# A change to a kernel

A Trainium2 kernel in Tile. Each change is traced through the code before it is run; then its result is given, and at the end why.

## The inputs

From the reference program:

~~~python
D_MODEL = 1024
BATCH = 1
SEQ = 256
DEPTH = 2
DEC_BATCH = 8
DEC_SEQ = 16
PAST_LEN = 128
CHUNK = 64
Q_BLOCK = 128
N_EVEN = (DEPTH + 1) // 2
N_ODD = DEPTH // 2
EPS = 1e-5
ROPE_THETA = 10000.0
N_MOD = 9
D_FF = ((8 * D_MODEL // 3 + 127) // 128) * 128
A_HEAD_DIM = 64
A_HEADS = D_MODEL // (4 * A_HEAD_DIM)
A_V_DIM = 2 * A_HEAD_DIM
A_SCALE = A_HEAD_DIM ** -0.5
MLA_HEADS = D_MODEL // 256
MLA_NOPE = 128
MLA_ROPE = 64
MLA_V = 128
MLA_Q_RANK = 3 * D_MODEL // 8
MLA_KV_RANK = D_MODEL // 4
MLA_SCALE = (MLA_NOPE + MLA_ROPE) ** -0.5
AB_IN = 2 * A_HEADS * 2 * A_HEAD_DIM + A_HEADS * A_V_DIM + MLA_Q_RANK + MLA_KV_RANK + MLA_ROPE
AB_OUT = A_HEADS * A_V_DIM + MLA_HEADS * MLA_V
C_HEAD_DIM = 64
C_HEADS = D_MODEL // C_HEAD_DIM
C_SCALE = C_HEAD_DIM ** -0.5
C_PAST_CHUNKS = 8
C_BAND_PAST = C_PAST_CHUNKS * CHUNK
C_BAND = C_BAND_PAST + CHUNK
REL_CLIP = 128
kernel_name = 'hybrid_streaming_encoder_step'
~~~

The reference program's inputs, by name, type and shape:

~~~text
x_prompt: float32 [1, 256, 1024]
x_sample: float32 [8, 16, 1024]
cache_a_k: float32 [1, 8, 128, 4, 2, 64]
cache_a_v: float32 [1, 8, 128, 4, 128]
cache_mla_latent: float32 [1, 8, 128, 256]
cache_mla_krope: float32 [1, 8, 128, 64]
cache_c_k: float32 [1, 8, 128, 16, 64]
cache_c_v: float32 [1, 8, 128, 16, 64]
c_prompt: float32 [1, 1024]
c_sample: float32 [8, 1024]
ada_w: float32 [2, 1024, 9216]
ada_b: float32 [2, 9216]
norm_g: float32 [2, 3, 1024]
ffn_w_in: float32 [2, 2, 1024, 5632]
ffn_w_out: float32 [2, 2, 2816, 1024]
ab_w_in: float32 [1, 1024, 2240]
a_lambda: float32 [1, 4, 64]
a_subln_g: float32 [1, 128]
mla_q_norm_g: float32 [1, 384]
mla_w_uq: float32 [1, 384, 768]
mla_kv_norm_g: float32 [1, 256]
mla_w_ukv: float32 [1, 256, 1024]
ab_w_out: float32 [1, 1024, 1024]
c_w_in: float32 [1, 1024, 3072]
c_rel_bias: float32 [1, 16, 257]
c_w_out: float32 [1, 1024, 1024]
final_norm_g: float32 [1024]
~~~

## The kernel

This version passes the check below. Parts that the changes do not touch are left out, as marked.

~~~python
import math
from contextlib import ExitStack
import concourse.bass as bass
import concourse.tile as tile
from concourse import mybir
from concourse._compat import with_exitstack
F32 = mybir.dt.float32
F32R = mybir.dt.float32r
BF16 = mybir.dt.bfloat16
AF = mybir.ActivationFunctionType
ALU = mybir.AluOpType
AX = mybir.AxisListType
PSUM = bass.MemoryType.PSUM
DRAM = bass.MemoryType.DRAM
D = 1024
KD = 8
NP = 256
NS = 8
LS = 16
NT = 384
# ... lines 21 to 23 left out
LK = PAST + LS
# ... lines 25 to 30 left out
WA, NPA, NSA = 4, 2, 3
WC, NPC, NSC = 4, 2, 3
class Weave:
    def __init__(self, width, ahead=1):
        self.width, self.ahead = width, ahead
        self.queue, self.live, self.done = [], [], set()
        self.turn = 0
        self.left = 0
    def add(self, make, stages, tag=None, need=(), load=None):
        self.queue.append([make, stages, tag, need, load])
        self.left += stages
    def fill(self):
        i = 0
        while len(self.live) < self.width and i < len(self.queue):
            make, stages, tag, need, load = self.queue[i]
            if all(n in self.done for n in need):
                self.queue.pop(i)
                arg = load() if load else None
                self.live.append([make(arg) if load else make(), tag])
# ... lines 50 to 55 left out
    def step(self, n=1):
        for _ in range(n):
# ... lines 58 to 63 left out
            try:
                next(gen)
                self.turn += 1
            except StopIteration:
                self.left += 1
                self.live.pop(self.turn)
                if tag:
                    self.done.add(tag)
    def pace(self, slots):
        self.step(-(-self.left // max(slots, 1)))
    def over(self, slots):
        count = iter(range(slots, 0, -1))
        return lambda: self.pace(next(count, 1))
    def until(self, *tags):
        for tag in tags:
            while tag not in self.done:
# ... lines 80 to 86 left out
def kernel_body(
    ctx: ExitStack, tc: tile.TileContext,
    x_prompt, x_sample, cache_a_k, cache_a_v, cache_mla_latent, cache_mla_krope,
    cache_c_k, cache_c_v, c_prompt, c_sample, ada_w, ada_b, norm_g, ffn_w_in, ffn_w_out,
# ... lines 91 to 94 left out
):
    nc = tc.nc
    pe, act, dve, pool, sp = nc.tensor, nc.scalar, nc.vector, nc.gpsimd, nc.sync
# ... lines 98 to 109 left out
    cst = ctx.enter_context(tc.tile_pool(name="cst", bufs=1))
    hpool = ctx.enter_context(tc.tile_pool(name="hpool", bufs=1))
    rawp = ctx.enter_context(tc.tile_pool(name="rawp", bufs=4))
    unitp = ctx.enter_context(tc.tile_pool(name="unitp", bufs=3))
    adap = ctx.enter_context(tc.tile_pool(name="adap", bufs=4))
    tmp = ctx.enter_context(tc.tile_pool(name="tmp", bufs=2))
    small = ctx.enter_context(tc.tile_pool(name="small", bufs=6))
    psum = ctx.enter_context(tc.tile_pool(name="psum", bufs=8, space=PSUM))
    N_UNITS, N_ADA, N_EXTRA = 3, 4, 4
    PR, SA = slice(0, NP), slice(NP, NT)
    BANKS = {"d": 4, "b": 3, "ada": 1}
    def bank(tag="b"):
        return psum.tile([128, 512], F32, tag=tag, name="bank", bufs=BANKS[tag])
    def seqs(ap):
        return ap.rearrange("p (s j) -> p s j", j=LS)
    ident = cst.tile([128, 128], F32, name="ident")
    act.dma_start(out=ident, in_=ident_in)
    ones = cst.tile([128, 128], F32, name="ones")
    dve.memset(ones, 1.0)
    epst = cst.tile([128, 1], F32, name="epst")
    dve.memset(epst, EPS)
    scT = cst.tile([128, KD, 32], F32, name="scT")
    dve.memset(scT, 0.0)
    adabT = cst.tile([128, 2, 72], F32, name="adabT")
    ngT = cst.tile([128, 56], F32, name="ngT")
    xT = [cst.tile([128, NT], F32, name=f"xT{d}") for d in range(KD)]
    modT = [cst.tile([128, 72, 9], F32, name=f"modT{l}") for l in range(2)]
    class Stream:
# ... lines 138 to 144 stand in the diff
        def dma(self):
            view = self.units[self.nd]
            t = rawp.tile(list(view.shape), F32, tag="raw", name="raw")
            sp.dma_start(out=t, in_=view)
            self.tiles.append(t)
            self.nd += 1
        def split(self):
            src = self.tiles.pop(0)
            h = unitp.tile(src.shape, F32R, tag="wh", name="wh")
            lo = unitp.tile(src.shape, F32R, tag="wl", name="wl")
            act.copy(out=h, in_=src)
            dve.tensor_tensor(out=lo, in0=src, in1=h.bitcast(F32), op=ALU.subtract)
            self.parts[self.ns] = (h, lo)
            self.ns += 1
            while len(self.tiles) < self.depth and self.nd < len(self.units):
                self.dma()
        def ahead(self, held=0):
            while self.ns < min(self.nu - held + N_UNITS, len(self.units)):
                self.split()
        def next(self, held=0):
            self.ahead(held)
            u = self.parts.pop(self.nu)
            self.nu += 1
            return u
    stream = Stream()
    def krows(w):
        return w.rearrange("(k p) f -> p k f", p=128)
    def add_cols(w, c0):
        for k0 in (0, 4):
            stream.add(krows(w)[:, k0:k0 + 4, c0:c0 + 256])
    EARLY = 3
    K_ROWS = ((0, 4), (4, 4), (8, 4), (12, 4), (16, 3), (19, 3))
# ... lines 177 to 185 stand in the diff
        for p in range(3):
            for k0, nk in K_ROWS:
                stream.add(w[:, k0:k0 + nk, p * 256:(p + 1) * 256])
        for d in (6, 7):
            for k0, nk in ((0, 8), (8, 8), (16, 6)):
                stream.add(w[:, k0:k0 + nk, d * 128:(d + 1) * 128])
        if final:
            for k0, nk in K_ROWS:
                stream.add(w[:, k0:k0 + nk, 768:1024])
    def add_tok(w, c0, n):
        for k0 in range(0, KD, 2):
            stream.add(krows(w)[:, k0:k0 + 2, c0:c0 + n])
    def add_out(w, parts):
        for ks in parts:
            for c0 in (0, 512):
                for k0 in ks:
                    stream.add(krows(w)[:, k0:k0 + 2, c0:c0 + 512])
    AB_PARTS = ((4,), (6,), (0, 2))
    C_PARTS = ((0, 2), (4, 6))
    add_ffn(0, 0, EARLY)
    for c0, n in ((1920, 320), (1536, 384), (0, 512), (512, 512), (1024, 512)):
        add_tok(ab_w_in[0], c0, n)
# ... lines 208 to 210 left out
    for t in range(4):
        for part in range(3):
            add_cols(c_w_in[0], part * D + t * 256)
# ... lines 214 to 216 left out
        (wh, wl), (xh, xl) = w, x
# ... lines 218 to 221 left out
    ADA_STEPS, ADA_BATCH = KD + 3, 4
    class Ada:
        def __init__(self):
            self.loads = [(l, m, k) for l, m in ADA for k in range(KD)]
            self.n = 0
            self.tiles = []
# ... lines 228 to 230 left out
        def load(self, pl=None, tag=None):
            l, m, k = self.loads[self.n]
            t = (pl or adap).tile([128, D], F32, tag=tag or "ada", name="ada")
            sp.dma_start(out=t, in_=ada_w[l][k * 128:(k + 1) * 128, m * D:(m + 1) * D])
            self.tiles.append((t, pl))
            self.n += 1
        def ahead(self):
            while self.n < len(self.loads):
                pl = self.extra if self.n // KD <= self.last and self.n % 2 else None
                if sum(p is pl for _, p in self.tiles) >= (N_EXTRA if pl else self.cap):
                    return
                self.load(pl)
        def run(self):
            for l, m in ADA:
                ps, due = None, []
                for k in range(KD):
                    due.append(k)
                    if len(due) >= min(ADA_BATCH, len(self.tiles)) or k == KD - 1:
                        ps = ps or bank("ada")
                        for kk in due:
                            t, _ = self.tiles.pop(0)
                            for g in range(4):
                                pe.matmul(out=ps[32 * g:32 * g + 32, 0:256], lhsT=scT[:, kk, :], rhs=t[:, g * 256:(g + 1) * 256],
                                          start=(kk == 0), stop=(kk == KD - 1), tile_position=(0, 32 * g))
                            self.ahead()
                        due = []
                    yield
                mrow = tmp.tile([128, 256], F32, tag="mrow", name="mrow", bufs=1)
                act.copy(out=mrow, in_=ps[:, 0:256])
                yield
                pt = ps[:, 256:512]
                for b in range(2):
                    pe.transpose(out=pt[:, b * 128:(b + 1) * 128], in_=mrow[:, b * 128:(b + 1) * 128], identity=ident)
                yield
                bias = adabT[:, l, m * 8:m * 8 + 8]
                for b in range(2):
                    dve.tensor_tensor(out=modT[l][:, m * 8:m * 8 + 8, :].rearrange("p (g b) s -> p b g s", b=2)[:, b],
                                      in0=pt[:, b * 128:(b + 1) * 128].rearrange("p (g s) -> p g s", s=32)[:, :, 0:9],
                                      in1=bias.rearrange("p (g b) -> p b g", b=2)[:, b].unsqueeze(2).to_broadcast([128, 4, 9]), op=ALU.add)
                self.finish(l, m, 0, KD)
                yield
        def finish(self, l, m, d, n):
            rows = modT[l][:, m * 8 + d:m * 8 + d + n, :]
            if m in (1, 4, 7):
                c = (l * 3 + m // 3) * 8 + d
                dve.tensor_scalar(out=rows, in0=rows, scalar1=1.0, scalar2=None, op0=ALU.add)
# ... lines 277 to 313 stand in the diff
                    return
                next(self.it)
                self.pos += 1
        def upto(self, l, m):
            self.limit = ADA_STEPS * (ADA.index((l, m)) + 1)
        def until(self, l, m):
            end = ADA_STEPS * (ADA.index((l, m)) + 1)
            self.limit = max(self.limit, end)
            self.step(end - self.pos)
    ada = Ada()
    def rstd_of(ss, n, dim):
        std = small.tile([128, n], F32, tag="std", name="std")
        act.activation(out=std, in_=ss, func=AF.Sqrt, scale=1.0 / dim, bias=epst)
        rs = small.tile([128, n], F32, tag="rstd", name="rstd")
        dve.reciprocal(out=rs, in_=std)
        return rs
    def warm(x):
        act.activation(out=small.tile([128, 1], F32, tag="warm", name="warm"), in_=x[:, NT - 1:NT], func=AF.Sqrt, scale=0.0, bias=epst)
    hT = [[None] * KD, [None] * KD]
    def new_h(d):
        for i in range(2):
            hT[i][d] = hpool.tile([128, NT], F32R, tag=f"h{i}{d}", name=f"h{i}{d}")
    class Norm:
        def __init__(self, l, j):
            self.mod = modT[l] if l is not None else None
# ... lines 339 to 341 left out
            self.xs = {}
        def full(self, d):
            sq = tmp.tile([128, NT], F32, tag="sq", name="sq", bufs=3)
            act.activation(out=sq, in_=xT[d], func=AF.Square)
            if self.acc is None:
                self.acc = tmp.tile([128, NT], F32, tag="acc", name="acc", bufs=1)
# ... lines 348 to 350 left out
            self.scale_s(d)
        def tail(self, d):
            sq = tmp.tile([128, NT], F32, tag="sq", name="sq", bufs=3)
            for tok in (PR, SA):
                act.activation(out=sq[:, tok], in_=xT[d][:, tok], func=AF.Square)
            self.late.append(sq)
            self.scale_s(d)
        def scale_s(self, d):
            if self.mod is not None:
                g1 = self.mod[:, (self.m0 + 1) * 8 + d, 1:9].unsqueeze(2).to_broadcast([128, NS, LS])
                self.xs[d] = tmp.tile([128, 128], F32, tag=f"xs{d}", name="xs", bufs=1)
                dve.tensor_tensor(out=seqs(self.xs[d]), in0=seqs(xT[d][:, SA]), in1=g1, op=ALU.mult)
        def sums(self, blocks):
            ps = bank()
            parts = [self.acc] + self.late
            for i, b in enumerate(blocks):
                for k, sq in enumerate(parts):
                    pe.matmul(out=ps[:, i:i + 1], lhsT=sq[:, b * 128:(b + 1) * 128], rhs=ones[:, 0:1], start=(k == 0), stop=(k == len(parts) - 1))
            return rstd_of(ps[:, 0:len(blocks)], len(blocks), D)
        def spread(self, rs):
            dg = tmp.tile([128, 3, 128], F32, tag="dg", name="dg", bufs=1)
            for b in range(3):
                if b == 2:
                    act.activation(out=dg[:, b, :], in_=ident, func=AF.Copy, scale=rs[:, b:b + 1])
                else:
                    dve.tensor_scalar(out=dg[:, b, :], in0=ident, scalar1=rs[:, b:b + 1], scalar2=None, op0=ALU.mult)
            self.bc = bank()
            pe.matmul(out=self.bc[:, 0:NT], lhsT=ones, rhs=dg.rearrange("p b c -> p (b c)"), start=True, stop=True)
            self.bs = tmp.tile([128, 128], F32, tag="bs", name="bs", bufs=1)
            act.copy(out=self.bs, in_=self.bc[:, SA])
        def h(self, ds=range(KD)):
            for d in ds:
                new_h(d)
                self.h_prompt(d, self.bc)
                self.h_sample(d, self.bs)
        def h_prompt(self, d, bc):
            g1 = self.mod[:, (self.m0 + 1) * 8 + d, 0:1]
            sh = self.mod[:, self.m0 * 8 + d, 0:1]
            u = tmp.tile([128, NP], F32, tag="up", name="up", bufs=2)
            dve.scalar_tensor_tensor(out=u, in0=bc[:, 0:NP], scalar=g1, in1=xT[d][:, PR], op0=ALU.mult, op1=ALU.mult)
            h, lo = hT[0][d][:, PR], hT[1][d][:, PR]
            act.activation(out=h, in_=u, func=AF.Identity, bias=sh, scale=1.0)
            dve.scalar_tensor_tensor(out=lo, in0=u, scalar=sh, in1=h.bitcast(F32), op0=ALU.add, op1=ALU.subtract)
        def h_sample(self, d, bs):
            sh = self.mod[:, self.m0 * 8 + d, 1:9].unsqueeze(2).to_broadcast([128, NS, LS])
            u = tmp.tile([128, 128], F32, tag="us", name="us", bufs=4)
            pool.tensor_tensor(out=u, in0=self.xs[d], in1=bs, op=ALU.mult)
            dve.tensor_tensor(out=seqs(u), in0=seqs(u), in1=sh, op=ALU.add)
            h, lo = hT[0][d][:, SA], hT[1][d][:, SA]
            act.copy(out=h, in_=u)
            pool.tensor_tensor(out=lo, in0=u, in1=h.bitcast(F32), op=ALU.subtract)
        def fill(self):
            pass
    def gate_p(l, mod, d, y):
        x = xT[d][:, PR]
        dve.scalar_tensor_tensor(out=x, in0=y[:, PR], scalar=modT[l][:, mod * 8 + d, 0:1], in1=x, op0=ALU.mult, op1=ALU.add)
    def gate_s(l, mod, d, y):
        x = xT[d][:, SA]
        g = modT[l][:, mod * 8 + d, 1:9].unsqueeze(2).to_broadcast([128, NS, LS])
        t = tmp.tile([128, 128], F32, tag="gt", name="gt")
        dve.tensor_tensor(out=seqs(t), in0=seqs(y[:, SA]), in1=g, op=ALU.mult)
        dve.tensor_tensor(out=x, in0=t, in1=x, op=ALU.add)
    def close(l, mod, ds, ys, norm):
        for d, y in zip(ds, ys):
            gate_p(l, mod, d, y)
            gate_s(l, mod, d, y)
            norm.tail(d)
        norm.spread(norm.sums(range(3)))
        norm.h()
        ada.upto(*norm.filled)
        ada.step(ADA_STEPS)
    def feature_part(banks, k0, slot=None):
        w = stream.next()
        n = w[0].shape[1]
        for kk in range(n):
            k = k0 + kk
            for mi in range(2):
                ms, out = slice(mi * 128, (mi + 1) * 128), banks[mi][:, 0:NT]
                pe.matmul(out=out, lhsT=w[0][:, kk, ms], rhs=hT[0][k], start=(k == 0), stop=False)
                pe.matmul(out=out, lhsT=w[1][:, kk, ms], rhs=hT[0][k], start=False, stop=False)
            if slot and (n == 2 or kk % 2):
                slot()
        for kk in range(n):
            k = k0 + kk
            for mi in range(2):
                pe.matmul(out=banks[mi][:, 0:NT], lhsT=w[0][:, kk, mi * 128:(mi + 1) * 128], rhs=hT[1][k], start=False, stop=(k == KD - 1))
    def feature_group(slot=None):
        banks = [bank("d"), bank("d")]
        for k0 in (0, 4):
            feature_part(banks, k0, slot)
        return banks
    def ffn(l, i, gate_mod, nxt, closing=None, early=(), side=iter(())):
        with ExitStack() as es:
            fp = es.enter_context(tc.tile_pool(name="ffn", bufs=1))
            ft = es.enter_context(tc.tile_pool(name="fft", bufs=2))
            if closing is None:
                ada.extra, ada.last = es.enter_context(tc.tile_pool(name="ffx", bufs=N_EXTRA)), ADA.index(nxt.filled)
            ah = [fp.tile([128, NT], F32R, name=f"ah{k}") for k in range(KF)]
            al = [fp.tile([128, NT], F32R, name=f"al{k}") for k in range(KF)]
            early = list(early)
            for p in range(11):
                if p >= 2:
                    next(side, None)
                g = early.pop(0) if early else feature_group()
                s = []
                for mi in range(2):
                    s.append(ft.tile([128, NT], F32, tag="s", name="s"))
                    act.activation(out=s[mi], in_=g[mi][:, 0:NT], func=AF.Silu)
                ada.step()
                u = early.pop(0) if early else feature_group()
                for mi in range(2):
                    k = 2 * p + mi
                    a = ft.tile([128, NT], F32, tag="a", name="a")
                    dve.tensor_tensor(out=a, in0=s[mi], in1=u[mi][:, 0:NT], op=ALU.mult)
                    act.copy(out=ah[k], in_=a)
                    dve.tensor_tensor(out=al[k], in0=a, in1=ah[k].bitcast(F32), op=ALU.subtract)
# ... lines 467 to 469 left out
            for p in range(3):
                y = [bank("d"), bank("d")]
                k0 = 0
                while k0 < KF:
                    w = stream.next()
                    n = w[0].shape[1]
                    for mi in range(2):
                        for kk in range(n):
                            k = k0 + kk
                            prod3(y[mi][:, 0:NT], [t[:, kk, mi * 128:(mi + 1) * 128] for t in w], (ah[k], al[k]), k == 0, k == KF - 1)
                    k0 += n
# ... lines 481 to 490 left out
            for d in (6, 7):
                y = bank("d")
                k0 = 0
                for _ in range(3):
                    w = stream.next()
                    n = w[0].shape[1]
                    for kk in range(n):
                        k = k0 + kk
                        prod3(y[:, 0:NT], [t[:, kk, :] for t in w], (ah[k], al[k]), k == 0, k == KF - 1)
                    k0 += n
# ... lines 501 to 503 left out
                if d == 6:
# ... lines 505 to 508 left out
                    warm(xT[6])
            close(l, gate_mod, [7], [y], nxt)
            ada.extra = None
    def out_product(y, c, ks, units):
        n = len(ks)
        for i in range(n):
            for j in range(2):
                k, w = ks[i] + j, units[i]
                prod3(y[:, 0:NT], [t[:, j, c:c + 128] for t in w], (hT[0][k], hT[1][k]), i == 0 and j == 0, j == 1 and i == n - 1)
    def out_half(l, ks, d0, mod, slot, done=None, left=None):
        units = [stream.next(i) for i in range(len(ks))]
        for d in range(d0, d0 + 4, 2):
            y = [bank("d"), bank("d")]
            for mi in range(2):
                out_product(y[mi], (d - d0 + mi) * 128, ks, units)
                slot()
# ... lines 525 to 527 left out
            for mi in range(2):
                gate_p(l, mod, d + mi, y[mi])
                gate_s(l, mod, d + mi, y[mi])
                if done:
                    done(d + mi)
    def out_part(l, ks, mod, slot):
        for d0 in (0, 4):
            out_half(l, ks, d0, mod, slot)
    def last_out(l, ks, mod, nxt):
# ... lines 537 to 539 left out
        warm(xT[3])
# ... lines 541 to 543 left out
    def split_h(d, src):
        new_h(d)
        act.copy(out=hT[0][d], in_=src)
        dve.tensor_tensor(out=hT[1][d], in0=src, in1=hT[0][d].bitcast(F32), op=ALU.subtract)
    def token_chunk(n, weave, slots):
        ps = [bank("d") for _ in range(3)]
        for ui in range(4):
            w = stream.next()
            for kk in range(2):
                k = 2 * ui + kk
                for b in range(3):
                    bs = slice(b * 128, (b + 1) * 128)
# ... lines 556 to 560 left out
    def token_cols(slot):
        ps = [bank("d") for _ in range(3)]
        for half in range(2):
            w = stream.next()
            for kk in range(4):
                k = 4 * half + kk
                for b in range(3):
                    bs = slice(b * 128, (b + 1) * 128)
# ... lines 569 to 573 left out
        sp.dma_start(out=prompt[b * 128:(b + 1) * 128, :] if b < 2 else sample, in_=src)
# ... lines 575 to 579 left out
    def soft_rows(S, regions, scale, P, n_rows=128):
# ... lines 581 to 595 left out
    def pt_prompt(P, pl):
        ps = bank()
        transposes(ps, [(P[:, i * 128:(i + 1) * 128], 128) for i in range(3)])
        pt = pl.tile([128, NT], F32, tag="pt", name="pt")
        act.copy(out=pt, in_=ps[:, 0:NT])
        return pt
    def pv_prompt(out, pt, v):
        ps = bank()
# ... lines 604 to 607 left out
    def ab_mixer(nxt):
        with ExitStack() as es:
            one = es.enter_context(tc.tile_pool(name="ab1", bufs=1))
            two = es.enter_context(tc.tile_pool(name="ab2", bufs=2))
# ... lines 612 to 732 left out
            def b_prompt(h):
# ... lines 734 to 739 left out
                P = two.tile([128, NT], F32, tag="P0", name="P")
# ... lines 741 to 743 left out
                pt = pt_prompt(P, two)
# ... lines 745 to 759 left out
                cl = adap.tile([128, 2, 320], F32, tag="ada", name="cl")
# ... lines 761 to 763 left out
            def b_sample(s2):
# ... lines 765 to 769 left out
                for i in range(2):
# ... lines 771 to 774 left out
                    c0 = NP + (2 * s2 + i) * LS
# ... lines 776 to 787 left out
                P = two.tile([128, LK], F32, tag="P0", name="Ps")
# ... lines 789 to 795 left out
                pt = two.tile([128, 2, 128], F32, tag="pt", name="pts")
# ... lines 797 to 843 left out
            def a_prompt(h):
# ... lines 845 to 853 left out
                P = twoa.tile([128, 2, NT], F32, tag="P2", name="P2", bufs=NPA)
# ... lines 855 to 862 left out
                pt = pt_prompt(P[:, 0, :], two)
# ... lines 864 to 872 left out
            def a_sample(s2, hf, kv):
                aqb, akT, av = at["aqb"], at["akT"], at["av"]
                c0 = NP + 2 * s2 * LS
# ... lines 876 to 886 left out
                P = twoa.tile([128, LK], F32, tag="Ps", name="Ps", bufs=NSA)
# ... lines 888 to 896 left out
                pt = twoa.tile([128, 2, 128], F32, tag="pts", name="pts", bufs=NSA)
# ... lines 898 to 914 left out
            def a_norm(hf):
# ... lines 916 to 924 left out
                for h in range(2):
# ... lines 926 to 932 left out
                    bc = bank()
                    pe.matmul(out=bc[:, 0:NT], lhsT=ones, rhs=dg.rearrange("p b c -> p (b c)"), start=True, stop=True)
                    o = twoa.tile([128, NT], F32, tag="on", name="on")
# ... lines 936 to 983 left out
            for ci, (gen, name) in enumerate(((aq_gen, "aq"), (ak_gen, "ak"))):
                ps = token_chunk(512, weave, 24 - 8 * ci)
                if ci == 0:
                    weave.until(*bqn_t, *bqr_t, "ql")
                    at["aqT"] = one.tile([128, 4, NP], F32, tag="cqT", name="aqT")
                    at["aqb"] = one.tile([128, 4, NS, 32], F32, tag="wukT", name="aqb")
# ... lines 990 to 1005 left out
            for b in range(3):
                (act.copy if b != 1 else dve.tensor_copy)(out=av[:, b, :], in_=ps[b])
                rows_out(av[:, b, :], a_v_p, a_v_s, b)
            weave.add(b_up, 4, "bu", [f"bs{i}" for i in range(4)])
# ... lines 1010 to 1013 left out
            twoa = es.enter_context(tc.tile_pool(name="aba2", bufs=2))
# ... lines 1015 to 1028 left out
            slot = weave.over(16)
            for ks in AB_PARTS[:2]:
                out_part(0, ks, 5, slot)
# ... lines 1032 to 1035 left out
    def toeplitz():
        e = tmp.tile([128, 384], F32, tag="sq", name="e", bufs=3)[0:16]
        sp.dma_start(out=e[:, 127:384], in_=c_rel_bias[0])
        dve.tensor_copy(out=e[:, 0:127], in_=e[:, 127:128].to_broadcast([16, 127]))
        yield
        rows = toep.rearrange("(q h j) -> h q j", q=128, h=16)
        for q in range(0, 128, 32):
            sp.dma_start(out=rows[:, q:q + 32, :], in_=e.unsqueeze(1).to_broadcast([16, 32, 384]))
# ... lines 1044 to 1047 left out
    def c_mixer(nxt):
        with ExitStack() as es:
            one = es.enter_context(tc.tile_pool(name="c1", bufs=1))
            two = es.enter_context(tc.tile_pool(name="c2", bufs=2))
            weave = Weave(WC)
            oraw = one.tile([128, KD, NT], F32, name="oraw")
            cqb = one.tile([128, KD, NS, 32], F32, name="cqb")
            pn = one.tile([128, 4, 128], F32, name="pn")
            bs = one.tile([128, 4, LK], F32, name="bs")
            for i in range(2):
                for h in range(4):
                    r = 64 * i + 16 * h
                    sp.dma_start(out=bs[r:r + 16, :, :], in_=toep_ap(127 + h * 384, [[16 * 384 - 1, 16], [4 * 384, 4], [1, LK]]))
            def tok_out(src, dst_p, dst_s, b, cols):
                sp.dma_start(out=dst_p[b * 128:(b + 1) * 128, cols] if b < 2 else dst_s[:, PAST - LS:PAST, cols], in_=src)
            def k_gen(ckT, b, tok):
                ps = bank()
                transposes(ps, [(tok[:, i * 128:(i + 1) * 128], 128) for i in range(2)])
                act.copy(out=ckT[:, :, b * 128:(b + 1) * 128], in_=ps[:, 0:256].rearrange("p (h q) -> p h q", h=2))
                yield
            def p_load(pr):
                bt = two.tile([128, 2, 256], F32, tag="bt", name="bt", bufs=NPC)
                sp.dma_start(out=bt, in_=toep_ap(127 + 2 * pr * 384, [[16 * 384 - 1, 128], [384, 2], [1, 256]]))
                pool.memset(bt[0:64, :, 192:256], NEG)
                return bt
            def c_prompt(qT, ckT, cv, pr, bt):
# ... lines 1074 to 1080 left out
                for hp in range(2):
# ... lines 1082 to 1084 left out
                    P = two.tile([128, NT], F32, tag="P", name="P", bufs=2 * NPC)
                    ri = soft_rows(s, QB, 1.0, P)
                    scale_rows(P, ri)
                    Ps.append(P)
                yield
                pts = []
                for hp in range(2):
                    ps = bank()
                    transposes(ps, [(Ps[hp][:, i * 128:(i + 1) * 128], 128) for i in range(3)])
                    pt = two.tile([128, NT], F32, tag="pt", name="pt", bufs=2 * NPC)
                    act.copy(out=pt, in_=ps[:, 0:NT])
                    pts.append(pt)
                yield
                ps = bank()
                for a, blk, c0, st, sp_ in ((0, 0, 0, True, True), (128, 0, 128, True, False), (128, 1, 256, False, True)):
                    for hp in range(2):
                        r = slice(64 * hp, 64 * hp + 64)
                        c = (2 * lp + hp) * 64
                        pe.matmul(out=ps[r, a:a + 128], lhsT=cv[:, blk, c:c + 64], rhs=pts[hp][:, c0:c0 + 128], start=st, stop=sp_, tile_position=(0, 64 * hp))
                dve.tensor_copy(out=oraw[:, pr, PR], in_=ps[:, 0:256])
                yield
            def s_load(s2, t):
                cols = slice(t * 256, (t + 1) * 256)
                kv = two.tile([128, 2, 2, 256], F32, tag="kv", name="kv", bufs=3)
                for j, src in enumerate((cck, ccv)):
                    sp.dma_start(out=kv[:, j], in_=src[2 * s2:2 * s2 + 2, :, cols].rearrange("s l c -> l s c"))
                return kv
            def c_sample(ckT, cv, s2, t, kv):
                cols = slice(t * 256, (t + 1) * 256)
                c0 = NP + 2 * s2 * LS
                kt = two.tile([128, 2, 2, LK], F32, tag="kts", name="kts", bufs=NSC)
                pool.tensor_copy(out=kt[:, :, :, 128:LK], in_=ckT[:, :, c0:c0 + 2 * LS].rearrange("p r (i j) -> p i r j", i=2))
                ps = bank()
                transposes(ps, [(kv[:, 0, i, r * 128:(r + 1) * 128], 128) for i in range(2) for r in range(2)])
                act.copy(out=kt[:, :, :, 0:128], in_=ps.rearrange("p (i r q) -> p i r q", i=2, r=2))
                yield
                S = bank()
                for i in range(2):
                    for r in range(2):
                        a = 64 * i + 32 * r
                        pe.matmul(out=S[a:a + 32, 0:LK], lhsT=cqb[:, 2 * t + r, 2 * s2 + i, :], rhs=kt[:, i, r, :], start=True, stop=True, tile_position=(0, a))
                dve.tensor_tensor(out=S[:, 0:LK], in0=S[:, 0:LK], in1=bs[:, t, :], op=ALU.add)
                P = two.tile([128, LK], F32, tag="Ps", name="Ps", bufs=NSC)
                ri = soft_rows(S, ((0, LK),), 1.0, P)
                for i in range(2):
                    c = (2 * s2 + i) * LS
                    act.copy(out=pn[64 * i:64 * i + 64, s2, c:c + LS], in_=P[64 * i:64 * i + 64, 128:LK])
# ... lines 1132 to 1134 left out
                pt = two.tile([128, 2, 128], F32, tag="pts", name="pts", bufs=NSC)
                act.copy(out=pt, in_=ps[:, 0:256].rearrange("p (a q) -> p a q", a=2))
                yield
                ps = bank()
                for j in range(2):
                    for i in range(2):
                        for r in range(2):
                            a = 64 * i + 32 * r
                            v = cv[:, 2, r * 128:(r + 1) * 128] if j else kv[:, 1, i, r * 128:(r + 1) * 128]
                            pe.matmul(out=ps[a:a + 32, 0:128], lhsT=pt[:, j, a:a + 32], rhs=v, start=(j == 0), stop=(j == 1), tile_position=(0, a))
                o = two.tile([128, 128], F32, tag="o", name="o", bufs=NSC)
                dve.tensor_scalar(out=o, in0=ps[:, 0:128], scalar1=ri, scalar2=None, op0=ALU.mult)
                for j, dst in enumerate((c_k_s, c_v_s)):
                    sp.dma_start(out=dst[2 * s2:2 * s2 + 2, 0:PAST - LS, cols].rearrange("s l c -> l s c"), in_=kv[LS:PAST, j])
# ... lines 1149 to 1152 left out
                for hp in range(2):
                    r = slice(64 * hp, 64 * hp + 64)
                    (act.copy if hp else dve.tensor_copy)(out=oraw[r, 2 * t:2 * t + 2, c0:c0 + 2 * LS].rearrange("p r (i j) -> p r i j", i=2), in_=v[r, :, :, hp, :])
                yield
            for t in range(4):
# ... lines 1158 to 1160 left out
                slot = weave.over(12)
                ps = feature_group(slot)
# ... lines 1163 to 1165 left out
                qT = two.tile([128, 2, NP], F32, tag="qT", name="qT")
                for mi in range(2):
                    act.activation(out=qT[:, mi, :], in_=ps[mi][:, PR], func=AF.Copy, scale=C_SCALE)
                    for hp in range(2):
                        r = slice(64 * hp, 64 * hp + 64)
                        dve.tensor_scalar(out=cqb[r, 2 * t + mi, :, 16 * hp:16 * hp + 16], in0=seqs(ps[mi][r, SA]), scalar1=C_SCALE, scalar2=None, op0=ALU.mult)
                ada.step()
                ps = token_cols(slot)
                ckT = two.tile([128, 2, NT], F32, tag="ckT", name="ckT")
                for b in range(3):
                    tok = two.tile([128, 256], F32, tag="tok", name="tok", bufs=4)
                    (act.copy if b != 1 else dve.tensor_copy)(out=tok, in_=ps[b][:, 0:256])
# ... lines 1178 to 1181 left out
                ps = token_cols(slot)
                weave.until(*[f"k{t}{b}" for b in range(3)])
                cv = two.tile([128, 3, 256], F32, tag="cv", name="cv")
                for b in range(3):
                    (act.copy if b != 1 else dve.tensor_copy)(out=cv[:, b, :], in_=ps[b][:, 0:256])
# ... lines 1187 to 1195 left out
                split_h(h, oraw[:, h, :])
            ada.until(1, 5)
            out_part(1, C_PARTS[0], 5, weave.over(8))
            weave.drain(lambda: ada.step())
            for h in range(4, 8):
                split_h(h, oraw[:, h, :])
            last_out(1, C_PARTS[1], 5, nxt)
    norms = {}
    for l in range(2):
        for j in range(3):
            norms[l, j] = Norm(l, j)
            norms[l, j].first, norms[l, j].wants, norms[l, j].filled = (l, 3 * j + 1), (l, 3 * j), (l, 3 * j + 2)
    with tc.tile_pool(name="start", bufs=1) as st:
        crow = st.tile([9, D], F32, name="crow")
        sp.dma_start(out=crow[0:1, :], in_=c_prompt)
        sp.dma_start(out=crow[1:9, :], in_=c_sample)
        arow = st.tile([72, 2, 128], F32, name="arow")
        act.dma_start(out=arow, in_=ada_b.rearrange("l (t p) -> t l p", p=128))
        grow = st.tile([56, 128], F32, name="grow")
        act.dma_start(out=grow[0:48, :], in_=norm_g.rearrange("l j (t p) -> (l j t) p", p=128))
        act.dma_start(out=grow[48:56, :], in_=final_norm_g.rearrange("(t p) -> t p", p=128))
# ... lines 1217 to 1233 stand in the diff
            for k in range(KD):
                pe.transpose(out=ps[:, 32 * k:32 * k + 9], in_=srow[:, k * 128:(k + 1) * 128], identity=ident[0:9, 0:9])
            dve.tensor_copy(out=scT[:, :, 0:9], in_=ps[:, 0:256].rearrange("p (k s) -> p k s", s=32)[:, :, 0:9])
            ss0 = small.tile([128, 3], F32, tag="ssl", name="ssl")
# ... lines 1238 to 1249 stand in the diff
            for l in range(2):
                pe.transpose(out=ps[:, 72 * l:72 * l + 72], in_=arow[:, l, :], identity=ident[0:72, 0:72])
# ... lines 1252 to 1304 stand in the diff
    ada.upto(0, 6)
    ada.cap = 2
    ab_mixer(norms[0, 2])
    ada.cap = N_ADA
    ada.upto(1, 0)
    ffn(0, 1, 8, norms[1, 0], side=toeplitz())
    ada.upto(1, 3)
    ffn(1, 0, 2, norms[1, 1])
    ada.upto(1, 6)
    c_mixer(norms[1, 2])
    fin = ctx.enter_context(tc.tile_pool(name="fin", bufs=1))
    ytok = fin.tile([128, 3, D], F32, name="ytok")
    def gained(d, i):
        tok, n = (PR, SA)[i], (2, 1)[i]
        xg = fin.tile([128, n * 128], F32, tag=f"xg{i}", name="xg", bufs=2)
        (dve if d == KD - 1 else pool).tensor_scalar(out=xg, in0=xT[d][:, tok], scalar1=ngT[:, 48 + d:49 + d], scalar2=None, op0=ALU.mult)
        return xg
    def rows(d, i, xg):
        n = (2, 1)[i]
        ps = bank()
        for b in range(n):
            pe.transpose(out=ps[:, b * 128:(b + 1) * 128], in_=xg[:, b * 128:(b + 1) * 128], identity=ident)
        act.copy(out=ytok[:, 2 * i:2 * i + n, d * 128:(d + 1) * 128], in_=ps[:, 0:n * 128].rearrange("p (b f) -> p b f", b=n))
    class Final(Norm):
# ... lines 1329 to 1336 left out
        def fill(self):
            for _ in range(2):
                if self.todo:
                    rows(*self.todo.pop(0))
    final = Final(None, 0)
    def finish(ah, al):
        w2 = slice(768, 1024)
        room = [adap.tile([128, D], F32, tag="ada", name="room") for _ in range(2)]
        gtok, gate, gx = room[0][:, 0:256], room[0][:, 256:512].rearrange("p (a f) -> p a f", a=2), room[0][:, 512:1024].rearrange("p (a f) -> p a f", a=2)
        sp.dma_start(out=gtok, in_=final_norm_g[w2].unsqueeze(0).to_broadcast([128, 256]))
        for j in range(2):
            dve.tensor_copy(out=seqs(gate[:, j, :]), in_=modT[1][:, 8 * 8 + 6 + j, 1:9].unsqueeze(2).to_broadcast([128, NS, LS]))
        warm(xT[5])
        for d in (6, 7):
            y = bank("d")
            k0 = 0
            while k0 < KF:
                w = stream.next()
                n = w[0].shape[1]
                for kk in range(n):
                    k = k0 + kk
                    prod3(y[:, PR], [t[:, kk, :] for t in w], (ah[k][:, PR], al[k][:, PR]), k == 0, k == KF - 1)
                k0 += n
                final.fill()
            gate_p(1, 8, d, y)
            sq = tmp.tile([128, NT], F32, tag="sq", name="sq", bufs=3)
            act.activation(out=sq[:, PR], in_=xT[d][:, PR], func=AF.Square)
            final.late.append(sq)
            final.todo.append((d, 0, gained(d, 0)))
            if d == 6:
                ps = bank()
                transposes(ps, [(gate[:, 0, :], 128), (gate[:, 1, :], 128), (xT[6][:, SA], 128), (xT[7][:, SA], 128)])
                act.copy(out=gx, in_=ps.rearrange("p (a f) -> p a f", a=2))
                ps = bank()
                pe.matmul(out=ps[:, 0:1], lhsT=final.acc[:, SA], rhs=ones[:, 0:1], start=True, stop=True)
                part = fin.tile([128, 1], F32, name="part")
                dve.tensor_scalar(out=part, in0=ps[:, 0:1], scalar1=1.0 / D, scalar2=EPS, op0=ALU.mult, op1=ALU.add)
# ... lines 1374 to 1376 left out
        for b in range(2):
            dve.tensor_scalar(out=ytok[:, b, :], in0=ytok[:, b, :], scalar1=rs[:, b:b + 1], scalar2=None, op0=ALU.mult)
            sp.dma_start(out=y_p[b * 128:(b + 1) * 128, :], in_=ytok[:, b, :])
        y = bank("d")
        k0 = 0
        while k0 < KF:
            w = stream.next()
            n = w[0].shape[1]
            for kk in range(n):
                k = k0 + kk
                prod3(y[:, 0:256], (ah[k][:, SA], al[k][:, SA]), [t[:, kk, :] for t in w], k == 0, k == KF - 1)
            k0 += n
        t, junk = room[1][:, 0:256], room[1][:, 256:512]
        ss = fin.tile([128, 1], F32, name="ss")
        dve.tensor_tensor(out=t, in0=y[:, 0:256], in1=gx[:, 0, :], op=ALU.mult)
        dve.tensor_tensor(out=t, in0=t, in1=gx[:, 1, :], op=ALU.add)
        act.activation(out=junk, in_=t, func=AF.Square, accum_out=ss)
        dve.tensor_tensor(out=ytok[:, 2, w2], in0=t, in1=gtok, op=ALU.mult)
        std = small.tile([128, 1], F32, tag="std", name="std")
        act.activation(out=std, in_=ss, func=AF.Sqrt, scale=1.0 / D, bias=part)
        rs = small.tile([128, 1], F32, tag="rstd", name="rstd")
        dve.reciprocal(out=rs, in_=std)
        act.activation(out=ytok[:, 2, 0:384], in_=ytok[:, 2, 0:384], func=AF.Copy, scale=rs)
        dve.tensor_scalar(out=ytok[:, 2, 384:1024], in0=ytok[:, 2, 384:1024], scalar1=rs, scalar2=None, op0=ALU.mult)
        sp.dma_start(out=y_s, in_=ytok[:, 2, :])
    ffn(1, 1, 8, final, finish)
_INS = ['x_prompt', 'x_sample', 'cache_a_k', 'cache_a_v', 'cache_mla_latent', 'cache_mla_krope',
        'cache_c_k', 'cache_c_v', 'c_prompt', 'c_sample', 'ada_w', 'ada_b', 'norm_g', 'ffn_w_in', 'ffn_w_out',
# ... lines 1405 to 1410 left out
def _constants():
    import numpy as np
    ident = np.eye(128, dtype=np.float32)
    pos = np.concatenate([np.arange(NP), np.tile(np.arange(PAST, PAST + LS), NS)]).astype(np.float32)
# ... lines 1415 to 1424 left out
def kernel(**inputs):
# ... lines 1426 to 1433 left out
    for name in _INS + list(consts):
        a = _np.ascontiguousarray(inputs[name] if name in inputs else consts[name])
        arrays[f"in_{name}_dram"] = a
        args.append(nc.dram_tensor(f"in_{name}_dram", a.shape, _mybir.dt.from_np(a.dtype), kind="ExternalInput").ap())
    for i, shape in enumerate(_OUTS):
        args.append(nc.dram_tensor(f"out_{i}_dram", shape, F32, kind="ExternalOutput").ap())
# ... lines 1440 to 1443 left out
~~~

## The check

Each version is built for the chip and then run in the instruction-level simulator with its race detector on. The run must end, and the outputs must be finite and agree with the reference within bounds. A version can fail by a data race, a semaphore race, a deadlock, NaN or inf, wrong values, a read of memory that it has not written, or a refusal by the build. The simulator fills memory that was never written with NaN and refuses most reads of bytes that still belong to an earlier tile. Tile gives a tile its slot at its first write; tiles of one tag take their slots in the order in which the code first writes them, while other ready work may be reordered; a deadlock over slots is found when the kernel is built. The race detector takes semaphore waits and drains, with what follows from them, as order. Queue order serves between TensorE's matmuls and transposes, except in the row-tile case below; on another engine it does not order a compute instruction's write after an earlier compute instruction's read, whatever the distance. It also counts as data races, when nothing orders them, two engines on one PSUM bank and 32-partition quadrant, reads included; two matmuls from different row tiles of one tiling mode into one bank and quadrant; and two Pool instructions in which different Q7 cores both read or both write the same 16 partitions, the cores being counted from each operand's start partition. A wait on an engine's compute instruction covers its earlier compute instructions. Most reads of SBUF or PSUM bytes last written under another tensor's name are refused, padding included.

## Change 1, to the kernel above

~~~diff
--- before.py
+++ after.py
@@ -138,7 +138,7 @@
         def __init__(self):
             self.units = []
             self.nd = self.ns = self.nu = 0
-            self.depth = 2
+            self.depth = 4
             self.tiles, self.parts = [], {}
         def add(self, view):
             self.units.append(view)
@@ -177,9 +177,11 @@
     def add_ffn(l, i, early=0, final=False):
         groups = [half * DFF + p * 256 for p in range(11) for half in range(2)]
         w = krows(ffn_w_in[l, i])
-        for k0 in range(0, KD, 2) if early else ():
+        n = 2 if (l, i) == (0, 0) else 4
+        for k0 in (0, 4):
             for c0 in groups[:early]:
-                stream.add(w[:, k0:k0 + 2, c0:c0 + 256])
+                for k in range(k0, k0 + 4, n):
+                    stream.add(w[:, k:k + n, c0:c0 + 256])
         for c0 in groups[early:]:
             add_cols(ffn_w_in[l, i], c0)
         w = krows(ffn_w_out[l, i])
@@ -277,37 +279,29 @@
                 dve.tensor_tensor(out=rows, in0=rows, in1=ngT[:, c:c + n].unsqueeze(2).to_broadcast([128, n, 9]), op=ALU.mult)
             if m in (2, 8):
                 dve.tensor_scalar(out=rows, in0=rows, scalar1=0.5, scalar2=None, op0=ALU.mult)
-        def quarter_load(self, pl, q):
+        def half_load(self, pl, m, half):
             tiles = []
-            for k in range(0, KD, 4):
-                for m in (1, 0):
-                    t = pl.tile([128, 4, 256], F32, tag="quarter", name="quarter", bufs=12)
-                    c0 = m * D + q * 256
-                    sp.dma_start(out=t, in_=ada_w[0][k * 128:(k + 4) * 128, c0:c0 + 256].rearrange("(k p) f -> p k f", p=128))
-                    tiles.append(t)
+            for k in range(0, KD, 2):
+                t = pl.tile([128, 2, 512], F32, tag="half", name="half", bufs=12)
+                sp.dma_start(out=t, in_=ada_w[0][k * 128:(k + 2) * 128, m * D + half * 512:m * D + half * 512 + 512].rearrange("(k p) f -> p k f", p=128))
+                tiles.append(t)
             return tiles
-        def quarter(self, tiles):
+        def half(self, m, half, tiles):
             ps = bank("ada")
-            for i in range(2):
-                for j in range(2):
-                    for k in range(4):
-                        for g in range(2):
-                            pe.matmul(out=ps[64 * j + 32 * g:64 * j + 32 * g + 32, 0:128], lhsT=scT[:, 4 * i + k, :],
-                                      rhs=tiles[2 * i + j][:, k, g * 128:(g + 1) * 128],
-                                      start=(i == 0 and k == 0), stop=(i == 1 and k == 3), tile_position=(0, 64 * j + 32 * g))
+            for k in range(KD):
+                for g in range(4):
+                    pe.matmul(out=ps[32 * g:32 * g + 32, 0:128], lhsT=scT[:, k, :], rhs=tiles[k // 2][:, k % 2, g * 128:(g + 1) * 128],
+                              start=(k == 0), stop=(k == KD - 1), tile_position=(0, 32 * g))
             mrow = tmp.tile([128, 256], F32, tag="mrow", name="mrow", bufs=1)
             act.copy(out=mrow[:, 0:128], in_=ps[:, 0:128])
             return ps, mrow
-        def quarter_mod(self, q, ps, mrow):
+        def half_mod(self, m, half, ps, mrow):
             pt = ps[:, 256:384]
             pe.transpose(out=pt, in_=mrow[:, 0:128], identity=ident)
-            for j, m in enumerate((1, 0)):
-                c = m * 8 + 2 * q
-                rows = modT[0][:, c:c + 2, :]
-                dve.tensor_tensor(out=rows, in0=pt[:, 64 * j:64 * j + 64].rearrange("p (g s) -> p g s", s=32)[:, :, 0:9],
-                                  in1=adabT[:, 0, c:c + 2].unsqueeze(2).to_broadcast([128, 2, 9]), op=ALU.add)
-                if m == 1:
-                    dve.tensor_tensor(out=rows, in0=rows, in1=ngT[:, 2 * q:2 * q + 2].unsqueeze(2).to_broadcast([128, 2, 9]), op=ALU.mult)
+            c = m * 8 + half * 4
+            dve.tensor_tensor(out=modT[0][:, c:c + 4, :], in0=pt.rearrange("p (g s) -> p g s", s=32)[:, :, 0:9],
+                              in1=adabT[:, 0, c:c + 4].unsqueeze(2).to_broadcast([128, 4, 9]), op=ALU.add)
+            self.finish(0, m, half * 4, 4)
         def step(self, n=1):
             for _ in range(n):
                 if self.pos >= self.limit:
@@ -1217,17 +1211,17 @@
         xtok = st.tile([128, 3, D], F32, name="xtok")
         for b in range(3):
             sp.dma_start(out=xtok[:, b, :], in_=xp_in[b * 128:(b + 1) * 128, :] if b < 2 else xs_in)
-        loads = [ada.quarter_load(st, 0)]
-        for _ in range(EARLY):
+        scale0, shift0 = ada.half_load(st, 1, 0), ada.half_load(st, 0, 0)
+        for _ in range(4):
             stream.dma()
-        loads.append(ada.quarter_load(st, 1))
+        scale1 = ada.half_load(st, 1, 1)
         norm = norms[0, 0]
         with tc.manual_schedule(engines={mybir.EngineType.PE, mybir.EngineType.Activation, mybir.EngineType.DVE, mybir.EngineType.Pool}):
             idle = bank("d")
             def keep(n):
                 for _ in range(n):
                     pe.matmul(out=idle[:, 0:128], lhsT=ones, rhs=ones, start=True, stop=True)
-            keep(11)
+            keep(10)
             srow = st.tile([9, D], F32, name="srow")
             act.activation(out=srow, in_=crow, func=AF.Silu)
             ps = bank()
@@ -1238,12 +1232,12 @@
             for b in range(3):
                 junk = st.tile([128, D], F32, name="junk")
                 act.activation(out=junk, in_=xtok[:, b, :], func=AF.Square, accum_out=ss0[:, b:b + 1])
-            keep(8)
+            keep(6)
             for d in range(KD):
                 ps = bank()
                 for b in range(3):
                     pe.transpose(out=ps[:, b * 128:(b + 1) * 128], in_=xtok[:, b, d * 128:(d + 1) * 128], identity=ident)
-                (act.copy if d % 3 == 2 else dve.tensor_copy)(out=xT[d], in_=ps[:, 0:NT])
+                (act.copy if d > 3 and d % 2 else dve.tensor_copy)(out=xT[d], in_=ps[:, 0:NT])
                 if d == 3:
                     rs = rstd_of(ss0, 3, D)
             ps = bank()
@@ -1252,53 +1246,55 @@
             pe.transpose(out=ps[:, 144:200], in_=grow, identity=ident[0:56, 0:56])
             dve.tensor_copy(out=adabT.rearrange("p l t -> p (l t)"), in_=ps[:, 0:144])
             dve.tensor_copy(out=ngT, in_=ps[:, 144:200])
-            dve.tensor_scalar(out=adabT[:, 0, 8:16], in0=adabT[:, 0, 8:16], scalar1=1.0, scalar2=None, op0=ALU.add)
+            keep(2)
             norm.spread(rs)
-            xn = [st.tile([128, NT], F32, name=f"xn{d}") for d in range(KD)]
-            def normal(d):
-                dve.tensor_tensor(out=xn[d], in0=xT[d], in1=norm.bc[:, 0:NT], op=ALU.mult)
-            def modulated(d):
+            ups = [st.tile([128, NP], F32, name=f"up{d}") for d in range(KD)]
+            uss = [st.tile([128, 128], F32, name=f"us{d}") for d in range(KD)]
+            def scaled(d):
+                norm.scale_s(d)
+                pool.tensor_tensor(out=uss[d], in0=norm.xs[d], in1=norm.bs, op=ALU.mult)
+                dve.scalar_tensor_tensor(out=ups[d], in0=norm.bc[:, 0:NP], scalar=modT[0][:, 8 + d, 0:1], in1=xT[d][:, PR], op0=ALU.mult, op1=ALU.mult)
+            def shifted(d):
                 new_h(d)
-                g1, sh = modT[0][:, 8 + d, 0:1], modT[0][:, d, 0:1]
-                us = tmp.tile([128, 128], F32, tag="us", name="us", bufs=4)
-                for i, (m, op) in enumerate(((8, ALU.mult), (0, ALU.add))):
-                    dve.tensor_tensor(out=seqs(us), in0=seqs(us if i else xn[d][:, SA]), in1=modT[0][:, m + d, 1:9].unsqueeze(2).to_broadcast([128, NS, LS]), op=op)
-                act.activation(out=hT[0][d][:, PR], in_=xn[d][:, PR], func=AF.Identity, bias=sh, scale=g1)
+                sh, us = modT[0][:, d, 0:1], uss[d]
+                dve.tensor_tensor(out=seqs(us), in0=seqs(us), in1=modT[0][:, d, 1:9].unsqueeze(2).to_broadcast([128, NS, LS]), op=ALU.add)
+                act.activation(out=hT[0][d][:, PR], in_=ups[d], func=AF.Identity, bias=sh, scale=1.0)
                 act.copy(out=hT[0][d][:, SA], in_=us)
+                dve.scalar_tensor_tensor(out=hT[1][d][:, PR], in0=ups[d], scalar=sh, in1=hT[0][d][:, PR].bitcast(F32), op0=ALU.add, op1=ALU.subtract)
                 pool.tensor_tensor(out=hT[1][d][:, SA], in0=us, in1=hT[0][d][:, SA].bitcast(F32), op=ALU.subtract)
-                u = tmp.tile([128, NP], F32, tag="up", name="up", bufs=2)
-                dve.tensor_scalar(out=u, in0=xn[d][:, PR], scalar1=g1, scalar2=sh, op0=ALU.mult, op1=ALU.add)
-                dve.tensor_tensor(out=hT[1][d][:, PR], in0=u, in1=hT[0][d][:, PR].bitcast(F32), op=ALU.subtract)
+            def modulation(m, half, tiles, n):
+                made = ada.half(m, half, tiles)
+                keep(n)
+                ada.half_mod(m, half, *made)
+            modulation(1, 0, scale0, 2)
             for d in range(4):
-                normal(d)
+                scaled(d)
+            keep(10)
+            modulation(0, 0, shift0, 2)
+            stream.split()
+            keep(5)
+            shifted(0)
+            shifted(1)
+            early = [[bank("d"), bank("d")], [bank("d"), bank("d")], [bank(), bank()]]
+            feature_part(early[0], 0)
+            shifted(2)
+            shifted(3)
+            feature_part(early[0], 2)
+            shift1 = ada.half_load(st, 0, 1)
+            for k0 in (0, 2):
+                feature_part(early[1], k0)
+            modulation(1, 1, scale1, 0)
+            for d in range(4, KD):
+                scaled(d)
+            for k0 in (0, 2):
+                feature_part(early[2], k0)
+            modulation(0, 1, shift1, 2)
             keep(6)
-            made = ada.quarter(loads[0])
-            keep(1)
-            ada.quarter_mod(0, *made)
-            stream.split()
-            keep(7)
-            modulated(0)
-            early = [[bank("d"), bank("d")], [bank("d"), bank("d")], [bank(), bank()]]
-            for q in range(4):
-                feature_part(early[0], 2 * q, lambda done=[]: q == 0 and not done and (done.append(1), modulated(1)))
-                if q == 0:
-                    for d in range(4, KD):
-                        normal(d)
-                if q < 2:
-                    loads.append(ada.quarter_load(st, q + 2))
-                feature_part(early[1], 2 * q)
-                if q < 3:
-                    made = ada.quarter(loads[q + 1])
-                    count = iter(range(2))
-                    def slot():
-                        if next(count) == 0:
-                            ada.quarter_mod(q + 1, *made)
-                            modulated(2 * q + 2)
-                            modulated(2 * q + 3)
-                    feature_part(early[2], 2 * q, slot)
-                else:
-                    feature_part(early[2], 2 * q)
-        stream.depth = 4
+            for d in range(4, KD):
+                shifted(d)
+            for banks in early:
+                for k0 in (4, 6):
+                    feature_part(banks, k0)
         ada.ahead()
     ada.upto(0, 3)
     ffn(0, 0, 2, norms[0, 1], early=early)
~~~

### Trace

**Step 1. The hunks in order.**
- `Stream.__init__`: `depth` goes from 2 to 4. It touches SBUF tag `raw` (`rawp`, `bufs=4`).
- `add_ffn`: the early units are listed by halves of k, then by group, then by pairs of k.
- `Ada`: `quarter_load`, `quarter` and `quarter_mod` become `half_load`, `half` and `half_mod`. They touch tag `half` (12 slots), PSUM tag `ada`, `mrow`, and `modT[0]` rows through `finish`.
- Start loads: `scale0`, `shift0`, four stream DMAs, then `scale1`. `keep(11)` becomes `keep(10)`.
- `keep(8)` becomes `keep(6)`, and the engine choice of the `xT` copies changes.
- Main part: the `+1.0` on `adabT` goes. `xn` becomes `ups` and `uss`. New helpers `scaled`, `shifted` and `modulation` appear, with a new order of `feature_part` and new places for `keep`, which writes `idle` (PSUM tag `d`). `stream.depth = 4` at the end goes.

**Step 2. Stream depth.** Can the `raw` slots block? Four `stream.dma()` calls fill four slots. The first `split` pops one tile and reads it with `act.copy` and a `dve.tensor_tensor`. Then `len(self.tiles)` is 3, so one more `dma` is issued, and it needs the slot just read. Both readers come earlier in the code, so the fifth load waits only for them. Closed by `src = self.tiles.pop(0)` standing before the `while`.

**Step 3. Unit order against use.** With `early=3` and `n=2` the list is g0 k0, g0 k2, g1 k0, g1 k2, g2 k0, g2 k2, then g0 k4, g0 k6, g1 k4, g1 k6, g2 k4, g2 k6. The uses are `feature_part(early[0], 0)` and `(early[0], 2)`, then `early[1]` at 0 and 2, `early[2]` at 0 and 2, then `for banks in early: for k0 in (4, 6)`. The two orders agree, unit by unit. Each bank sees `start` only at `k == 0` and `stop` at k = 7 of the low product. The values match.

**Step 4. `half_load` and its slots.** Each tile is [128, 2, 512] fp32, 4 KiB per partition, the same as the old [128, 4, 256]. Three loads of four fill the 12 slots. `shift1` takes the slots of `scale0`, whose readers are the matmuls of `modulation(1, 0, scale0, 2)`, earlier in the code. Matmul k reads `tiles[k // 2][:, k % 2, ...]`: k=0 gives tile 0 row 0, k=3 gives tile 1 row 1, k=7 gives tile 3 row 1. The loaded rows `k * 128:(k + 2) * 128` agree.

**Step 5. Modulation values.** Is the removed `+1.0` on `adabT[:, 0, 8:16]` made up? `half_mod` ends with `self.finish(0, m, half * 4, 4)`. For m=1 that adds 1.0 to rows 8+d and multiplies by `ngT` from c = d. For m=0 neither branch runs. Group g of the transpose holds feature block `half*4 + g`, as `c = m * 8 + half * 4` requires. It is made up. All column tiles of `half` stand in row tile 0, on separate quadrants, so no row-tile conflict arises.

**Step 6. New operands.** `scaled` has Pool read `norm.xs[d]` and `norm.bs`, both SBUF, with `bs` written in `spread`. `norm.bc` in PSUM is one of the two inputs of a VectorE operation, the other being `xT` in SBUF, which the Trainium skill's PSUM page allows (at most one tensor input from PSUM). `ups` and `uss` take 8 KiB + 4 KiB per partition, the same 12 KiB as `xn`. `shifted` reads only what `scaled` wrote for the same d. `scale_s` reads `modT` rows through `self.m0`, whose line is left out.

**Step 7. Tag `b`.** It has three slots. `norm.bc` lives until `scaled(7)`, whose instructions come before `feature_part(early[2], 0)`. `early[2]` holds two. One for `bc` and two for `early[2]` fit in three, and the transposes before them have ended their reads.

**Step 8. Tag `ada`.** One slot. Every `modulation` call makes the bank, copies it, transposes into it and reads it before the next call makes another. This closes on the order inside `modulation`.

**Step 9. Tag `d`.** `BANKS = {"d": 4, ...}`. Tiles in order of first write: `idle` at the first `keep(10)`, then `early[0][0]`, `early[0][1]`, `early[1][0]`, `early[1][1]`. That is five tiles in four slots, so `early[1][1]` can have a slot only when `idle` is released. The other four cannot help: the `early` banks are read first by `ffn(0, 0, 2, norms[0, 1], early=early)`, after the whole block.

When is `idle` released? A release depends on all accessors of the tile. Before the change the last `keep` was `keep(7)`, ahead of `early`, so `idle` was finished by then. After the change, `feature_part(early[1], 0)` writes `early[1][1]` at its second `mi`, and later the code still has `modulation(0, 1, shift1, 2)`, which runs `keep(2)`, and then `keep(6)`. Both issue `pe.matmul(out=idle[:, 0:128], ...)`. (`modulation(1, 1, scale1, 0)` has `keep(0)` and issues none.)

**Step 10. Could the late `keep` matmuls go first?** They read only `ones` and write `idle`, so a free scheduler could lift them. But the block is under `tc.manual_schedule(engines={mybir.EngineType.PE, ...})`, and PE is named there, which fixes the PE order to the code order. So the first matmul into `early[1][1]` stands before `keep(2)` and `keep(6)` on PE, and needs the release of `idle`, which needs those matmuls to be done. They wait behind it. This is a cycle, with no data or timing in it.

**Step 11. Remaining places.** `wh` and `wl` have three slots each. The split of unit 3 waits for the matmuls of `feature_part(early[0], 0)`, which are earlier on PE and need only units 0 and the `hT` pieces written before. No second cycle shows there. The copies `d > 3 and d % 2` only move between ACT and DVE, and each writes its own `xT[d]`.

**Step 12. Weighing.** Values, shapes and the other slots close. The slot cycle on tag `d` holds on every schedule that keeps the PE order, and is met while the kernel is built, before any simulated read. The forecast is a deadlock over slots: `early[1][1]` waiting for `idle`, with `keep(2)` and `keep(6)` behind it. The remaining doubt is whether `manual_schedule` holds the PE order strictly.

Verdict before the run: it deadlocks (chance of passing: 5 in 100).

### Result

The version deadlocked.

~~~text
DeadlockException: Deadlock detected!
Tile bank_397 (needed by I-472, InstMatmult from kernel.py::423) is waiting for a slot of tag 'd' of pool 'psum' (bufs=4); all of that tag's slots are held by bank_151, bank_394, bank_395, bank_396.
Tile wh_482 (needed by I-484, InstTensorCopy from kernel.py::155) is waiting for a slot of tag 'wh' (without tag= or offset=, a tile's tag is its name) of pool 'unitp' (bufs=3); all of that tag's slots are held by wh_406, wh_438, wh_464.
Tile raw_486 (needed by I-487, InstDMACopy from kernel.py::148) is waiting for a slot of tag 'raw' (without tag= or offset=, a tile's tag is its name) of pool 'rawp' (bufs=4); all of that tag's slots are held by raw_404, raw_410, raw_442, raw_468.
Tile ada_926 (needed by I-927, InstDMACopy from kernel.py::236) is waiting for a slot of tag 'ada' (without tag= or offset=, a tile's tag is its name) of pool 'adap' (bufs=4); all of that tag's slots are held by ada_773, ada_775, ada_777, ada_779.
If the tiles on a line above must be live at the same time, raise bufs= for their tag or give some of them another tag.
  line 1436, in kernel: with _tile.TileContext(nc) as tc:
~~~

## Trying a fix

Step 9 found it: `bank_397`, needed by I-472, is `early[1][1]`; holder `bank_151` is `idle`, kept live by the later `keep(2)` and `keep(6)`. The `wh`, `raw` and `ada` lines follow. Those matmuls need another bank: tag `b` has one free after `scaled(7)`.

~~~diff
--- before.py
+++ after.py
@@ -1289,4 +1289,5 @@
             for k0 in (0, 2):
                 feature_part(early[2], k0)
+            idle = bank()
             modulation(0, 1, shift1, 2)
             keep(6)
~~~

`keep` looks `idle` up at each call, so the old tile ends at `keep(5)` and frees a slot of tag `d` before `early`. The new tile is the third in tag `b` beside the two of `early[2]`; it waits for the readers of `norm.bc`, all earlier in code, the last of them fed by `modulation(1, 1, scale1, 0)`. No PSUM total changes. The remaining risk is a fault behind the deadlock, in values or in a left-out line. Chance of passing: 88 in 100.

The patched version passed the check.

The run confirms that a separate tag `b` tile for the late `keep` calls ends the deadlock, though the patched version was not run on a chip. The patch cures the fault for the check: all eight late filler matmuls stay, and `idle` on tag `d` ends at `keep(5)`. It gives up the third slot of tag `b`, which `early[2]` leaves free, while those fillers run.

## Why change 1 failed

A slot is released only after all accessors of its tile, and under a fixed engine order an earlier instruction cannot wait for a release that a later one on that engine must bring about. The message gives the tag and the holders of its slots, and the code gives the order of the accessors. Before the change the last filler, `keep(7)`, stood ahead of the early banks, so the four slots of tag `d` sufficed.

On a chip. The build stops while the instructions are being ordered, so no program exists and nothing reaches a chip.

The trace in hindsight. Steps 9 and 10 decided it, and the message confirms the tag, the count of four and a waiting matmul.

One sentence of step 6 is false: `shifted` reads not only what `scaled` wrote for the same d but also the shift rows of `modT[0]`, which `half_mod` writes earlier in the code. Nothing in the verdict turns on it.

Step 6 noted that `self.m0` is set on a left-out line. Step 10 rested on `manual_schedule` fixing PE order, which no printed line states; the result settles that doubt, since a PE order free to lift the `keep` matmuls would have freed `idle`. The patched version also settles that the new unit order, the `half` slots and tags `b` and `ada` build and run there, with tag `b` holding the new filler tile beside `early[2]`.

To carry over. When the last use of a tile is moved later under a fixed engine order, look at each first write of another tile of its tag that now stands before that use. The tiles of the tag whose release waits for instructions behind that write, counted together with the newly written tile, must fit in `bufs`; tiles that are released by then do not count.
